# A change to a kernel

A Trainium2 kernel in Tile. Each change is traced through the code before it is run; then its result is given, and at the end why.

## The inputs

From the reference program:

~~~python
D_MODEL = 1024
BATCH = 1
SEQ = 1024
DEPTH = 1
GRID_W = 64
CTX_LEN = 256
HEAD_DIM = 64
N_Q_HEADS = 8
N_KV_HEADS = 2
GROUP = N_Q_HEADS // N_KV_HEADS
WINDOW = 128
BLOCK = 128
ROPE_THETA = 10000.0
N_FOURIER_GROUPS = 4
FOURIER_GROUP_CH = 128
FOURIER_W = N_FOURIER_GROUPS * FOURIER_GROUP_CH
Q_W = N_Q_HEADS * HEAD_DIM
KV_W = N_KV_HEADS * HEAD_DIM
IN_W = Q_W + 2 * KV_W + FOURIER_W + 2 * D_MODEL
D_FF = 2816
CONV_WIDTH = 3
EPS = 1e-6
NEG = -1e30
kernel_name = "hybrid_swa_fnet_convffn_dit_block"
_drawn_inputs = setup_inputs
def setup_inputs(seed: int = 0) -> dict:
    key = jax.random.key(seed)
    ks = jax.random.split(key, 19)
    f32 = jnp.float32
    D = D_MODEL
    def nrm(k, shape, s):
        return jax.random.normal(k, shape, f32) * s
    return {
        'x': nrm(ks[0], (BATCH, SEQ, D), 1.0),
        'c': nrm(ks[1], (BATCH, D), 1.0),
        'ctx': nrm(ks[2], (BATCH, CTX_LEN, D), 1.0),
        'c_ctx': nrm(ks[3], (D,), 1.0),
        'w_mod': nrm(ks[4], (DEPTH, D, 6 * D), 0.5 * D ** -0.5),
        'b_mod': nrm(ks[5], (DEPTH, 6 * D), 0.01),
        'g_pre1': 1.0 + nrm(ks[6], (DEPTH, D), 0.05),
        'g_post1': 1.0 + nrm(ks[7], (DEPTH, D), 0.05),
        'g_pre2': 1.0 + nrm(ks[8], (DEPTH, D), 0.05),
        'g_post2': 1.0 + nrm(ks[9], (DEPTH, D), 0.05),
        'w_in': nrm(ks[10], (DEPTH, D, IN_W), D ** -0.5),
        'sink': nrm(ks[11], (DEPTH, N_Q_HEADS), 0.5),
        'w_pa': nrm(ks[12], (DEPTH, Q_W, D), Q_W ** -0.5),
        'w_pf': nrm(ks[13], (DEPTH, FOURIER_W, D), FOURIER_W ** -0.5),
        'w_out': nrm(ks[14], (DEPTH, D, D), D ** -0.5),
        'w_up': nrm(ks[15], (DEPTH, D, 2 * D_FF), D ** -0.5),
        'conv_w': nrm(ks[16], (DEPTH, CONV_WIDTH, D_FF), CONV_WIDTH ** -0.5),
        'conv_b': nrm(ks[17], (DEPTH, D_FF), 0.01),
        'w_down': nrm(ks[18], (DEPTH, D_FF, D), D_FF ** -0.5),
    }
def setup_inputs(seed=0):
    import zlib
    import numpy as np
    out = dict(_drawn_inputs(seed))
    spreads = {}
    factors = {'b_mod': 3.678,
     'g_pre1': 3.364,
     'g_post1': 3.702,
     'g_pre2': 2.998,
     'g_post2': 3.798,
     'sink': 64.0,
     'conv_b': 28.297}
    for name, (base, spread) in spreads.items():
        noise = np.random.default_rng([zlib.crc32(name.encode()), seed]).standard_normal(out[name].shape)
        drawn = base * np.exp(spread * noise) if base else spread * noise
        out[name] = __import__('jax').numpy.asarray(drawn.astype(out[name].dtype))
    for name, factor in factors.items():
        out[name] = (out[name] * factor).astype(out[name].dtype)
    return out
~~~

## The kernel

This version passes the check below. Parts that the changes do not touch are left out, as marked.

~~~python
import math
from contextlib import ExitStack
import numpy as np
import concourse.bass as bass
import concourse.tile as tile
from concourse import mybir
from concourse._compat import with_exitstack
F = mybir.dt.float32
R = mybir.dt.float32r
AF = mybir.ActivationFunctionType
ALU = mybir.AluOpType
AX = mybir.AxisListType
P = 128
D = 1024
S = 1024
# ... lines 16 to 30 left out
def block_kernel(ctx: ExitStack, tc: tile.TileContext, t: dict, out: bass.AP, dbg: dict):
# ... lines 32 to 48 left out
    store = nc.sync.dma_start
# ... lines 50 to 61 left out
    def mm3(ps, a, b, start, stop):
        (ah, al), (bh, bl) = a, b
        nc.tensor.matmul(ps, ah, bh, start=start, stop=False, skip_group_check=True)
        nc.tensor.matmul(ps, ah, bl, start=False, stop=False, skip_group_check=True)
        nc.tensor.matmul(ps, al, bh, start=False, stop=stop, skip_group_check=True)
# ... lines 67 to 79 left out
    sga_d, sgf_d = dscr("sga_d", [D, S]), dscr("sgf_d", [D, S])
    mf_d = dscr("mf_d", [D, S])
    x1_d = dscr("x1_d", [S, D])
    gt_d = dscr("gt_d", [2, P, D])
# ... lines 84 to 122 left out
    MOV = {"P1": "B11", "P2": "B21", "P3": "B22", "P4": "T4n", "P5": "T1", "P6": "T2", "P7": "T3"}
    OPS = ("B11", "B21", "T2", "T1", "T3", "T4n", "B22")
    def hb_tiles(hp, ops, n, ta="ha", tb="hb"):
# ... lines 126 to 131 left out
    def hb_puts(hb, o, srcs, eng=None):
        for i, ks in ((0, slice(0, 3)), (1, slice(3, 4))):
            for c, src in srcs.items():
                split(*(x[i][:, :, c * P:(c + 1) * P] for x in hb[o]), src.rearrange("p (k n) -> p k n", k=4)[:, ks, :], eng)
    def hb_part(hb, o, cs, k0, k1, eng=None):
        for c, src in cs.items():
            for i, (a, b) in enumerate(((0, 3), (3, 4))):
                a, b = max(a, k0), min(b, k1)
                if a < b:
                    split(*(x[i][:, a - 3 * i:b - 3 * i, c * P:(c + 1) * P] for x in hb[o]),
                          src[:, a * P:b * P].rearrange("p (k n) -> p k n", n=P), eng)
    def moving(hb):
        return {o: [[a[:, 0, :], a[:, 1, :], a[:, 2, :], b[:, 0, :]] for a, b in hb[o]] for o in hb}
# ... lines 145 to 156 left out
    def wino(pairs, items, psf, hooks, slots=False, seng=None):
# ... lines 158 to 211 left out
        def do_mm(j, p, ks=None):
            d, (_, _, nm, hb, nk) = st[j], pairs[j]
# ... lines 214 to 217 left out
            bh, bl = hb[MOV[p]]
# ... lines 219 to 274 left out
        def run2(k0, k1):
            for k in range(k0, k1):
# ... lines 277 to 311 left out
        def main(k):
# ... lines 313 to 315 left out
            after(k)
        def after(k):
            for fn in later.pop(k, ()):
                fn()
            if post.get(k):
                fn = post.pop(k)()
                if fn:
                    later.setdefault(k + 2, []).append(fn)
        def run(k0, k1):
            for k in range(k0, k1):
# ... lines 326 to 330 left out
            if k1 == m:
                after(m)
        def mm(k, ks=None):
            do_mm(*items[k], ks)
        def evac(k, late=False):
            post[k + 1] = do_evac(*items[k])
            if not late:
                after(k)
# ... lines 339 to 342 left out
        return run, lead, main, do_load, do_conv, do_add, mm, evac, after, st
    psA = pool("psA", 1, space=PSUM)
    def ps(name):
        return psA.tile([P, 512], F, tag="ps", name=name, bufs=8)
    for r0 in range(0, VROWS, P):
# ... lines 348 to 350 left out
        pv = ps(f"pv{r0}")
# ... lines 352 to 357 left out
    hb = hb_tiles(hbp, ("B11", "T1"), 4, "ga", "gb")
# ... lines 359 to 366 left out
    hraw = {}
# ... lines 368 to 432 left out
                eng.tensor_scalar(out=o, in0=i, scalar1=a, scalar2=b, op0=ALU.mult, op1=ALU.add)
    def x_turn(tk):
        pt[tk] = transpose8(xs[tk], ps, f"x{tk}")
    pt = {}
    def x_raw(tk):
        hraw[tk, 1] = s(f"hr{tk}1")
        copy(hraw[tk, 1], pt[tk][1])
    def x_first(tk, ks=range(4), kh=0, eng=None):
        if ks[0] == 0:
            hraw[tk, kh] = s(f"hr{tk}{kh}")
        affine(hraw[tk, kh], pt[tk][kh], kh, eng, ks)
    def x_second(tk, ks, eng):
        affine(hraw[tk, 1], hraw[tk, 1], 1, eng, ks)
    modp = {}
    sel0 = misc.tile([P, P], F, name="sel0")
    nc.vector.tensor_scalar_mul(sel0, ones, sel[:, 0:1])
    def mod_rows(q, ks):
        if ks[0] == 0:
            modp[q] = ps(f"mr{q}")
        for k in ks:
            g = k % 4 * 32
            nc.tensor.matmul(modp[q][g:g + 32, :], sv32[:, k, :], wms[q, k], start=k < 4, stop=k >= 4, skip_group_check=True)
    def mod_copy(q):
        rows = s(f"mc{q}")
        nc.vector.tensor_copy(rows, modp[q])
        modp[q] = rows
    def mod_turn(q):
        pm = ps(f"pm{q}")
        for i in range(4):
            nc.tensor.matmul(pm[:, 2 * i:2 * i + 2], modp[q][:, i * P:(i + 1) * P], sel, start=True, stop=True)
        modp[q] = pm
    def mod_vec(q):
        k0, ks = 2 * q, slice(2 * q, 2 * q + 2)
        for c in range(2):
            add(sx[:, c, ks], modp[q][:, c:4:2], vec[:, VSH1 + k0:VSH1 + k0 + 2])
            add(ax[:, c, ks], modp[q][:, 4 + c:8:2], vec[:, VSC1 + k0:VSC1 + k0 + 2])
            nc.vector.scalar_tensor_tensor(out=ax[:, c, ks], in0=ax[:, c, ks], scalar=1.0, in1=vec[:, VG1 + k0:VG1 + k0 + 2],
                                           op0=ALU.add, op1=ALU.mult)
    w_in = t["w_in"]
    ropet = [[misc.tile([P, 512], F, tag=f"rope{i}{h}", name=f"rope{i}{h}") for h in range(2)] for i in range(2)]
    def rope_load():
        for i in range(2):
            for h in range(2):
                load(out=ropet[i][h], in_=t["rope"][i, :, h * 512:(h + 1) * 512])
    SWAP = [(i + 16) % 32 for i in range(32)]
    def w_quads(w, c1, c2):
        def ld(key, q):
            c, kh = (c1, c2)[int(key[1]) - 1], int(key[2]) - 1
            load(out=q.rearrange("p (k c) -> p k c", k=4),
                 in_=w[kh * 512:(kh + 1) * 512, c:c + P].rearrange("(k p) c -> p k c", p=P))
        return ld
    def raw_evac(post, name):
        def ev(q, pst, sn):
            d = s(f"c{q}_{name}")
            if sn is None:
                copy(d, pst)
            else:
                add(d, pst, sn)
            return lambda: post(q // 10 - 1, q % 10 - 1, d)
        return ev
    def rope_split(src, h, name, dst, r):
        sh = s(f"sh{name}")
        nc.vector.stream_shuffle(sh, src, SWAP)
        mul(sh, sh, ropet[1][h], nc.gpsimd)
        mul(src, src, ropet[0][h])
        add(src, src, sh, nc.gpsimd)
        def done():
            hi, lo = s(f"rh{name}", R), s(f"rl{name}", R)
            split(hi, lo, src)
            for d, part in zip(dst, (hi, lo)):
                store(out=d[r:r + P, h * 512:(h + 1) * 512], in_=fbits(part))
        return done
    def post_kv(m, h, d):
        if m == 0:
            return rope_split(d, h, f"k{h}", (kh_d, kl_d), 0)
        store(out=v_d[:, h * 512:(h + 1) * 512], in_=d)
    def post_q(j):
        def post(m, h, d):
            return rope_split(d, h, f"q{j + m}{h}", (qh_d, ql_d), (j + m) * P)
        return post
# ... lines 513 to 519 stand in the diff
        def post(m, h, d):
            ft[j + m, h] = d
        return post
    mov = moving(hb)
    def w_in_pair(c1, c2, post, nm):
        return (w_quads(w_in, c1, c2), raw_evac(post, nm), nm, mov, 4)
    def g_pair(j):
        return w_in_pair(GA0 + j * P, GF0 + j * P, post_g(j), f"g{j}")
    pairs = []
    for j in range(6):
        pairs.append(g_pair(j))
        if j == 2:
            pairs.append(w_in_pair(K0, V0, post_kv, "kv"))
        if j in (2, 4):
            pairs.append(w_in_pair(Q0 + (j - 2) * P, Q0 + (j - 1) * P, post_q(j - 2), f"q{j - 2}"))
    pairs += [w_in_pair(F0 + j * P, F0 + (j + 1) * P, post_f(j), f"f{j}") for j in (0, 2)]
    pairs += [g_pair(j) for j in (6, 7)]
    items = wino_items(len(pairs), START)
    hooks = {}
# ... lines 539 to 554 stand in the diff
            for k in range(4):
                nc.tensor.matmul(pc[:, k:k + 1], rows[:, k * P:(k + 1) * P], sel[:, 0:1], start=True, stop=True)
            ks = slice(h * 4, h * 4 + 4)
            if w == 0:
                add(s2[:, ks], pc[:, :4], vec[:, VSH2 + h * 4:VSH2 + h * 4 + 4])
            else:
# ... lines 561 to 567 stand in the diff
    wmt, rowp = {}, {}
    def ada_load(g, ks, spare=True):
        for k in ks:
            if k < 6 and spare:
                if k % 3 == 0:
                    st_.append(hbp.tile([P, 3, 512], F, tag="ha", name=f"wa{g}{k}", bufs=10))
                wmt[g, k] = st_[-1][:, k % 3, :]
                load(out=wmt[g, k], in_=w_mod[k * P:(k + 1) * P, groups[g][0]:groups[g][0] + 512])
            else:
                wmt[g, k] = wm_load(k, groups[g][0])
    def ada_rows(g, half):
        if half == 0:
            rowp[g] = ps(f"ar{g}")
        for k in range(half * 4, half * 4 + 4):
            o = k % 4 * 32
            nc.tensor.matmul(rowp[g][o:o + 32, :], sv32[:, k, :], wmt[g, k], start=k < 4, stop=k >= 4, skip_group_check=True)
    def ada_copy(g):
# ... lines 585 to 599 stand in the diff
        ss = tiny(f"css{i}", 2, 8)
        for h in range(2):
            load(out=xt[h], in_=t["ctx"][i * P:(i + 1) * P, h * 512:(h + 1) * 512])
            junk = s(f"jc{i}{h}")
            nc.scalar.activation(out=junk, in_=xt[h], func=AF.Square, accum_out=ss[:, h:h + 1])
        r = rstd_of(ss, f"c{i}")
        for h in range(2):
            nc.vector.tensor_scalar_mul(xt[h], xt[h], r)
        cxt[i] = xt
    def ctx_turn(i):
        for kh, pt in enumerate(transpose8(cxt[i], ps, f"c{i}")):
            for k in range(4):
                kk = kh * 4 + k
                if i == 0 and k % 2 == 0:
                    hcr[kk // 2] = s(f"hcr{kk // 2}")
                o = (kk % 2) * L + i * P
                o, a, b = hcr[kk // 2][:, o:o + P], ax[:, 1, kk:kk + 1], sx[:, 1, kk:kk + 1]
                if kh == 0:
                    nc.scalar.activation(out=o, in_=pt[:, k * P:(k + 1) * P], func=AF.Identity, scale=a, bias=b)
                else:
                    nc.vector.tensor_scalar(out=o, in0=pt[:, k * P:(k + 1) * P], scalar1=a, scalar2=b, op0=ALU.mult, op1=ALU.add)
    def ctx_split():
        for j in range(4):
            hc[j] = (s(f"hch{j}", R), s(f"hcl{j}", R))
            split(*hc[j], hcr[j])
    fold = {}
    tu = small.tile([P, 12], F, tag="tu", name="tu")
    tu2 = small.tile([P, 8], F, tag="tu2", name="tu2")
    pt_ = small.tile([P, 16], F, tag="pt_", name="pt_")
    def fold_group(g):
        f0, f1 = ft[g, 0], ft[g, 1]
        for h in range(2):
            for e in range(2):
                o = g * 4 + h * 2 + e
                nc.vector.tensor_reduce(out=pt_[:, o:o + 1], in_=ft[g, h][:, e::2], op=ALU.add, axis=AX.X)
        o = g * 4
        sub(tu[:, g:g + 1], pt_[:, o:o + 1], pt_[:, o + 1:o + 2])
        sub(tu2[:, g:g + 1], pt_[:, o + 2:o + 3], pt_[:, o + 3:o + 4])
        add(tu[:, g:g + 1], tu[:, g:g + 1], tu2[:, g:g + 1])
        fe, fo = s(f"fe{g}"), s(f"fo{g}")
        add(fe[:, 1:], f0[:, 1:], f1[:, :0:-1], nc.gpsimd)
        sub(fo[:, 1:], f0[:, 1:], f1[:, :0:-1], nc.gpsimd)
        nc.vector.tensor_copy(tu[:, 4 + g:5 + g], fe[:, 256:257])
        nc.vector.tensor_copy(tu[:, 8 + g:9 + g], fo[:, 256:257])
        fold[g] = []
        for w, src in enumerate((fe, fo)):
            d = s(f"fd{g}{w}")
            for e, op in enumerate((add, sub) if w == 0 else (sub, add)):
                op(d[:, e * 256 + 1:e * 256 + 256], src[:, 1:256], src[:, 511:256:-1], nc.gpsimd if w else None)
                if w == 0:
                    op(d[:, e * 256:e * 256 + 1], f0[:, 0:1], f1[:, 0:1])
                else:
                    nc.vector.memset(d[:, e * 256:e * 256 + 1], 0.0)
            fold[g].append(d)
    NI = len(items)
    where = {it: k for k, it in enumerate(items)}
    NP = len(pairs)
    for g in range(4):
        at(where[NP - 4 + g // 2, "P3"] + 2 + g % 2, lambda g=g: fold_group(g))
    at(NI - 14, lambda: ctx_norm(0))
    at(NI - 13, lambda: ctx_norm(1))
    at(NI - 10, lambda: ctx_turn(0))
    at(NI - 8, lambda: ctx_turn(1))
    at(NI - 6, ctx_split)
    vT, dtr = [], {}
    def late_loads(i):
        if i == 0:
            c128.append(s("c128"))
            load(out=c128[0][:, :2 * P], in_=t["dftc"])
            alt.append(s("alt"))
            load(out=alt[0], in_=t["alt"].to_broadcast([P, 512]))
        elif i == 1:
            for j in range(4):
                wkv[j] = s(f"wkv{j}")
                load(out=wkv[j].rearrange("p (k c) -> p k c", k=2),
                     in_=w_in[j * 256:(j + 1) * 256, K0:K0 + 256].rearrange("(k p) c -> p k c", p=P))
        elif i == 2:
            for j in range(4):
                wr = wkv[j]
                wkv[j] = (s(f"wkvh{j}", R), s(f"wkvl{j}", R))
# ... lines 680 to 689 left out
    for i, k in enumerate((14, 11)):
        at(NI - k, lambda i=i: late_loads(i))
    run, lead, main, pre, conv, sums, mm, evac, after, st = wino(pairs, items, ps, hooks, seng=nc.vector)
    with tc.manual_schedule():
# ... lines 694 to 711 left out
        hb.update(hb_tiles(hbp, [o for o in OPS if o not in hb], 10))
        mov.update(moving(hb))
# ... lines 714 to 742 left out
        hb_part(hb, "B11", {c: hraw[c, 0] for c in (0, 2, 1, 3)}, 0, 2)
# ... lines 744 to 752 left out
            x_first(tk, (2, 3), 0, alt_(tk))
        mm(1, range(2))
        conv(2, "P1")
        hb_part(hb, "B11", {c: hraw[c, 0] for c in (0, 2, 1, 3)}, 2, 4)
        mm(2, range(2))
        mod_rows(2, range(8))
        ada_load(1, range(KT))
        mm(0, range(2, 4))
        mod_copy(2)
        mod_turn(2)
        mm(1, range(2, 4))
        mod_vec(2)
        engs = (nc.vector, None, None, nc.vector)
        b21 = {c: hraw[c, 1] for c in (0, 1, 3, 2)}
        for c in range(4):
            x_second(c, (0, 1), engs[c])
        mod_rows(3, range(4))
        mm(2, range(2, 4))
        mod_rows(3, range(4, 8))
        ada_load(2, range(KT))
        hb_part(hb, "B21", b21, 0, 2)
        conv(0, "P2")
        mod_copy(3)
        mod_turn(3)
        x_square(4)
        x_square(5)
        mod_vec(3)
        def turn(tk, kh):
            p_ = ps(f"ptx{tk}{kh}")
            for k in range(4):
                nc.tensor.transpose(p_[:, k * P:(k + 1) * P], xs[tk][kh][:, k * P:(k + 1) * P], ident)
            pt.setdefault(tk, {})[kh] = p_
        def t1(c, eng=None):
            sub(hraw[c, 0], hraw[c + 4, 0], hraw[c, 0], eng)
        for c in range(4):
            x_second(c, (2, 3), engs[c])
        hb_part(hb, "B21", b21, 2, 4)
        mm(3)
        x_norm(4)
        for tk in (4, 5):
            x_scale(tk, 0, nc.vector)
        conv(1, "P2")
        x_square(6)
        x_square(7)
        for tk in (4, 5):
            turn(tk, 0)
        conv(2, "P2")
        mm(4)
        x_norm(6)
        for tk in (6, 7):
            x_scale(tk, 0, nc.vector)
        for tk in (4, 5):
            x_first(tk, range(4), 0, alt_(tk))
        ada_rows(0, 0)
        for tk in (6, 7):
            turn(tk, 0)
        for tk in (6, 7):
            x_first(tk, range(4), 0, alt_(tk))
        mm(5)
        ada_rows(0, 1)
        for c in range(4):
            t1(c)
        sums(0, "S1")
        hb_puts(hb, "T1", {c: hraw[c, 0] for c in range(4)})
        conv(0, "P5")
        ada_copy(0)
        ada_load(3, range(KT))
        for tk in range(4, 8):
            x_scale(tk, 1, None)
        ada_rows(1, 0)
        ada_rows(1, 1)
        ada_copy(1)
        ada_load(4, range(KT))
        for tk in (4, 5):
            turn(tk, 1)
        for j in range(3):
            evac(j)
        for j in range(3, 6):
            evac(j, True)
        sums(1, "S1")
# ... lines 833 to 839 stand in the diff
        sums(2, "S1")
        conv(2, "P5")
        for tk in (6, 7):
            x_first(tk, range(4), 1)
        mm(7)
        ada_rows(2, 0)
        for j in range(3):
            sums(j, "S3")
            sums(j, "S2")
# ... lines 849 to 855 stand in the diff
        ada_copy(2)
# ... lines 857 to 883 stand in the diff
            sub(hraw[c, 0], hraw[c, 1], hraw[c, 0])
        for k in range(-12, 12):
# ... lines 886 to 897 stand in the diff
        for k in range(15, 17):
            lead(k)
            mm(k)
            evac(k)
    run(17, NI - 5)
    with tc.manual_schedule():
        lead(NI - 5)
        lead(NI - 4)
        mm(NI - 5)
        evac(NI - 5)
        for i in range(3, 5):
            late_loads(i)
        late_loads(2)
        mm(NI - 4)
        mm(NI - 3)
        evac(NI - 3)
        pkv = [ps(f"pkv{m}") for m in range(2)]
        for j in range(4):
            wh, wl = wkv[j]
            for k in range(2):
                for m in range(2):
                    o = k * 256 + m * P
                    mm3(pkv[m][:, :L], (wh[:, o:o + P], wl[:, o:o + P]), tuple(x[:, k * L:(k + 1) * L] for x in hc[j]),
                        j == 0 and k == 0, j == 3 and k == 1)
        c128, alt = c128[0], alt[0]
        ptu = ps("ptu")
        nc.tensor.matmul(ptu[:, :8], c128[:, :P], tu[:, :8], start=True, stop=True)
        nc.tensor.matmul(ptu[:, 8:12], c128[:, P:2 * P], tu[:, 8:12], start=True, stop=True)
        mm(NI - 2)
        mm(NI - 1)
        misc.release()
        hbp.release()
        mid = pool("mid", 1, side="right")
        miscA = pool("miscA", 1, side="left")
        def m2(name, dtype=F):
            return mid.tile([P, 512], dtype, tag="m", name=name, bufs=28)
        def mp(name, w, dtype=F):
            return mid.tile([P, 640], dtype, tag="p", name=name, bufs=12)[:, :w]
        def m4(name, dtype=F):
            return mid.tile([P, 1024], dtype, tag="l", name=name, bufs=6)
        dtab = {}
        def dft_table(w):
            for j in range(2):
                if w == 0:
                    hi, lo = m2(f"dth{w}{j}", R), m2(f"dtl{w}{j}", R)
                else:
                    hi, lo = mp(f"dth{w}{j}", 512, R), mp(f"dtl{w}{j}", 512, R)
                split(hi, lo, dtr[w, j])
                dtab[w, j] = (hi, lo)
        kst = []
        for kv in range(NKV):
            kt_ = m4(f"kst{kv}", R)
            load(out=fbits(kt_[0:64, :]), in_=kh_d[kv * 64:(kv + 1) * 64, :])
            load(out=fbits(kt_[64:128, :]), in_=kl_d[kv * 64:(kv + 1) * 64, :])
            kst.append(kt_)
        mask = miscA.tile([P, 1152], F, tag="mask", name="mask")
        load(out=mask, in_=t["mask"])
        snk = miscA.tile([P, NH], F, tag="snk", name="snk")
        load(out=snk, in_=t["sink"].to_broadcast([P, NH]))
        dft_table(0)
        kcs = s("kcs", R)
        split(kcs[:, :L], kcs[:, L:], pkv[0][:, :L])
        vcT = s("vcT")
        copy(vcT[:, :L], pkv[1][:, :L])
        tuo = small.tile([P, 12], F, tag="tuo", name="tuo")
        nc.vector.tensor_copy(tuo, ptu[:, :12])
        kc = m2("kc", R)
        for kv in range(NKV):
            load(out=fbits(kc[0:64, kv * L:(kv + 1) * L]), in_=fbits(kcs[kv * 64:(kv + 1) * 64, :L]))
            load(out=fbits(kc[64:128, kv * L:(kv + 1) * L]), in_=fbits(kcs[kv * 64:(kv + 1) * 64, L:]))
        for j in range(2):
            dtr[1, j] = s(f"dt1{j}")
            load(out=dtr[1, j], in_=t["dft"][1, j * P:(j + 1) * P, :])
        nsnk = miscA.tile([P, NH], F, tag="nsnk", name="nsnk")
        nc.vector.tensor_scalar_mul(nsnk, snk, -1.0)
        after(NI - 2)
        evac(NI - 2)
        after(NI - 1)
        evac(NI - 1)
        after(NI)
        psA.release()
    psB = pool("psB", 1, space=PSUM)
    def ps1(name, tag="ps", bufs=2):
        return psB.tile([P, 512], F, tag=tag, name=name, bufs=bufs)
    vst = {}
    def v_stack(i, src):
        pv = ps1(f"pvs{i}", "pt")
        for k in range(2):
            nc.tensor.transpose(pv[:, k * P:(k + 1) * P], src[:, k * P:(k + 1) * P], ident)
        vt = m2(f"vst{i}", R)
        hi = vt.rearrange("p (b x d) -> p b x d", b=4, x=2)
        pvv = pv[:, :256].rearrange("p (b d) -> p b d", b=4)
        copy(hi[:, :, 0, :], pvv)
        sub(hi[:, :, 1, :], pvv, fbits(hi[:, :, 0, :]))
        vst[2 * i] = (vt, 0)
        vst[2 * i + 1] = (vt, 2 * P)
    four, chan = {}, {}
    def dft_chan(g):
        chan[g] = []
        for w in range(2):
            pa_ = ps1(f"pab{g}{w}", "pt")
            for j in range(4):
                nc.tensor.matmul(pa_[:, j * P:(j + 1) * P], fold[g][w][:, j * P:(j + 1) * P], c128[:, w * P:(w + 1) * P], start=True, stop=True)
            hi, lo = s(f"abh{g}{w}", R), s(f"abl{g}{w}", R)
            split(hi, lo, pa_)
            chan[g].append((hi, lo))
    pqs = {}
    def dft_pos(g, wide=False):
        if wide:
            pp = psB.tile([P, 1024], F, tag="ss", name=f"ppq{g}", bufs=2)
            pq = pqs[g] = [pp[:, :512], pp[:, 512:]]
        else:
            pq = pqs[g] = [ps1(f"ppq{g}{w}") for w in range(2)]
        for w in range(2):
            for e in range(2):
                for j in range(2):
                    c, cs = e * 2 + j, slice(e * 256, e * 256 + 256)
                    mm3(pq[w][:, cs], tuple(x[:, c * P:(c + 1) * P] for x in chan[g][w]), tuple(x[:, cs] for x in dtab[w, j]), j == 0, j == 1)
    def dft_out(g):
        pq = pqs[g]
        tmp = s(f"ftm{g}")
        o0, o1 = s(f"fr0{g}"), s(f"fr1{g}")
        for w, e in ((0, 0), (1, 1)):
            cs = slice(e * 256, e * 256 + 256)
            m = 4 + 4 * w + g
            nc.vector.scalar_tensor_tensor(out=tmp[:, cs], in0=alt[:, :256], scalar=tuo[:, m:m + 1], in1=pq[w][:, cs], op0=ALU.mult, op1=ALU.add)
        sub(o0[:, 0::2], tmp[:, :256], pq[1][:, :256])
        sub(o0[:, 1::2], pq[0][:, 256:], tmp[:, 256:])
        add(o1[:, 510:0:-2], tmp[:, 1:256], pq[1][:, 1:256])
        add(o1[:, 511::-2], pq[0][:, 256:], tmp[:, 256:])
        nc.vector.tensor_copy(o1[:, 0:1], tuo[:, g:g + 1])
        for h, o in ((0, o0), (1, o1)):
            four[g, h] = (s(f"fh{g}{h}", R), s(f"fl{g}{h}", R))
            split(*four[g, h], o, None if g == 3 else nc.gpsimd)
    aT = {(kv, h): m4(f"aT{kv}{h}") for kv in range(NKV) for h in range(2)}
    def att_load(b, kv):
        nm = f"{b}{kv}"
        qs = []
        for i, src in enumerate((qh_d, ql_d)):
            q_ = miscA.tile([P, 512], R, tag="q", name=f"qs{nm}{i}", bufs=6)
            for half in range(2):
                load(out=fbits(q_[half * 64:half * 64 + 64, :]).rearrange("p (g q) -> p g q", g=GRP),
                     in_=src[kv * 256:(kv + 1) * 256, b * P:(b + 1) * P].rearrange("(g d) q -> d g q", d=HD))
            qs.append(q_)
        return qs
    class Unit:
        def __init__(self, b, kv):
            self.b, self.kv, self.nm = b, kv, f"{b}{kv}"
            self.k0, self.k1 = max(0, b - 1), min(NT, b + 2)
            self.nl = (self.k1 - self.k0) * P
            self.w = self.nl + L
            mo = P if b == 0 else 0
            self.mk = mask[:, 640:640 + self.w] if b == NT - 1 else mask[:, mo:mo + self.w]
            self.tiles = list(range(self.k0, self.k1)) + [8, 9]
            self.qs = att_load(b, kv)
            self.pt, self.parts = {}, {}
        def score(self, g):
            lo = 512 - self.nl
            if g == 0:
                self.mx = tiny(f"mx{self.nm}", 4, 16)
            ssc = psB.tile([P, 1024], F, tag="ss", name=f"ss{self.nm}{g}", bufs=2)
            for i in range(2):
                nc.tensor.matmul(ssc[:, lo:512], self.qs[i][:, g * P:(g + 1) * P], kst[self.kv][:, self.k0 * P:self.k1 * P], start=i == 0, stop=i == 1)
# ... lines 1061 to 1115 left out
    def pf_load(i):
        j, h = divmod(i, 2)
        if j < KT:
# ... lines 1119 to 1121 left out
            load(out=pfs[i], in_=sgf_d[j * P:(j + 1) * P, h * 512:(h + 1) * 512])
# ... lines 1123 to 1126 left out
    def pf_tile(i, ks):
# ... lines 1128 to 1133 left out
        if ks[-1] == 3:
            mul(pfs[i], pfp[i], pfs[i])
            store(out=mf_d[j * P:(j + 1) * P, h * 512:(h + 1) * 512], in_=pfs[i])
# ... lines 1137 to 1170 left out
    def pa_load(j, h, alloc):
        pal[j, h] = (alloc(f"sga{j}{h}"), alloc(f"mf{j}{h}"))
        for x, src in zip(pal[j, h], (sga_d, mf_d)):
# ... lines 1174 to 1267 left out
    def ps(name):
        return psC.tile([P, 512], F, tag="ps", name=name, bufs=8)
# ... lines 1270 to 1278 left out
    def wo_load(k, h):
        raw = s(f"wor{k}{h}")
        load(out=raw, in_=t["w_out"][k * P:(k + 1) * P, h * 512:(h + 1) * 512])
        if h == 0:
            if k == 0:
                w0 = [hbl.tile([P, 3, 512], R, tag="ha", name=f"w0a{i}", bufs=4)[:, j, :] for i in range(4) for j in range(3)]
                w0s.extend(w0 + [hbl.tile([P, 1, 512], R, tag="hb", name=f"w0b{i}", bufs=4)[:, 0, :] for i in range(4)])
# ... lines 1286 to 1289 left out
    for i, (j, h) in enumerate(PA):
        if i % 2 == 0 and 4 <= i // 2 + 4 < KT:
            paw[i // 2 + 4] = merge_w(t["w_pa"], i // 2 + 4, "pa")
        if i >= EARLY:
            pa_tile(j, h, ps(f"pa{j}{h}"))
# ... lines 1295 to 1298 left out
    for h in range(2):
        load(out=G1[h], in_=gt_d[0, :, h * 512:(h + 1) * 512])
    def y_mm(tk, h, ks=range(KT)):
        if ks[0] == 0:
            yp[tk] = ps(f"y{tk}{h}")
# ... lines 1304 to 1312 left out
    def x1_store(tk):
        for h in range(2):
            store(out=x1_d[tk * P:(tk + 1) * P, h * 512:(h + 1) * 512], in_=xr[tk][h])
# ... lines 1316 to 1345 left out
    def y_turn(tk):
        pt[tk] = transpose8([zn[tk, h] for h in range(2)], ps, f"z{tk}")
# ... lines 1348 to 1366 left out
    CH = [(0, HF % 3)] + [(c, 3) for c in range(HF % 3, HF, 3)]
# ... lines 1368 to 1373 left out
    def g_store(f, p, *parts):
        c, k = place[f % HF]
        for d, x in zip(g_d[c, p], parts):
            store(out=d[:, :, k * P:(k + 1) * P].rearrange("m p t -> p m t"), in_=x.rearrange("p (m t) -> p m t", t=P))
# ... lines 1378 to 1428 left out
    def d_load(c, kh, n):
        k0, nk = CH[c]
        res = []
        for k in range(nk):
            raw = s(f"wd{c}{kh}{n}{k}")
            r = (kh * HF + k0 + k) * P
# ... lines 1435 to 1437 left out
    def d_place(c, o):
        slot = (c * 7 + OPS.index(o)) % 9
        parts = []
        for i in range(2):
# ... lines 1442 to 1445 left out
            else:
                hp, n = (hbl, 4) if slot == 7 and i == 0 else (hbp, 10)
                parts.append([hp.tile([P, 1, 512], R, tag="hb", name=f"d{o}{c}{i}{k}", bufs=n)[:, 0, :] for k in range(3)])
        dmov[c][o] = parts
    def d_prep(c, jl):
# ... lines 1451 to 1464 left out
        def split_at(i, o, n, k):
            at(i, lambda: put(o, n, k))
            at(i + 1, lambda: put_low(o, n, k))
        first = c == 0
        for i, a in zip((-4, -2, -1, 0, 2) if first else (-10, -8, -7, -5, 1),
                        (("11", 0, 0), ("21", 1, 0), ("12", 0, 1), ("22", 1, 1), ("21b", 1, 0))):
            at(i0 + i, lambda a=a: ld(*a))
        for k in range(nk):
# ... lines 1473 to 1475 left out
            at(i0 + e + k, lambda k=k: diff("11", "12", "11", k, nc.gpsimd))
            at(i0 + e + 1 + k, lambda k=k: diff("T2", "22", "11", k))
            at(i0 + e + 2 + k, lambda k=k: diff("12", "22", "12", k, nc.gpsimd))
            split_at(i0 + (5 if first else 2) + k, "T2", "T2", k)
            split_at(i0 + (7, 5)[not first] + k, "T1", "11", k)
            at(i0 + 6 + k, lambda k=k: diff("T2", "21b", "T2", k, nc.gpsimd))
            split_at(i0 + (9, 8)[not first] + k, "T3", "12", k)
            split_at(i0 + 11 + k, "T4n", "T2", k)
# ... lines 1484 to 1498 left out
    def d_store(i, n):
        store(out=out[i * P:(i + 1) * P, n * 512:(n + 1) * 512], in_=yd[i, n])
# ... lines 1501 to 1542 left out
    hb = hb_tiles(hbl, ("B11", "B21"), 4)
    mov = moving(hb)
# ... lines 1545 to 1559 left out
    def load_g2():
        for h in range(2):
            G2.append(s(f"G2{h}"))
            load(out=G2[h], in_=gt_d[1, :, h * 512:(h + 1) * 512])
    at(pos[NF - 1, "P3"] + 6, swap_misc)
    at(pos[NF + 12, "P1"], load_g2)
    run, ahead, flush, due, pre, conv, sums, mm, evac, st = wino(pairs, items, ps, hooks, True)
    with tc.manual_schedule():
        for tk in range(NT):
# ... lines 1569 to 1598 left out
            if 3 <= tk:
                hb_puts(hb, "B11", {tk - 3: h2[tk - 3, 0]})
                hb_puts(hb, "B21", {tk - 3: h2[tk - 3, 1]}, nc.gpsimd)
# ... lines 1602 to 1607 left out
        hb.update(hb_tiles(hbp, OPS[2:], 10))
        mov.update(moving(hb))
# ... lines 1610 to 1638 left out
        hb_puts(hb, "T1", {0: h2[0, 0], 1: h2[1, 0]})
# ... lines 1640 to 1646 left out
        hb_puts(hb, "T1", {2: h2[2, 0], 3: h2[3, 0]})
# ... lines 1648 to 1670 left out
        hb_puts(hb, "T2", {c: h2[c, 0] for c in range(4)})
# ... lines 1672 to 1680 left out
        hb_puts(hb, "T3", {c: h2[c + 4, 0] for c in range(4)})
# ... lines 1682 to 1691 left out
        hb_puts(hb, "T4n", {c: h2[c, 0] for c in range(4)})
        hb_puts(hb, "B22", {c: h2[c + 4, 1] for c in range(4)})
# ... lines 1694 to 1763 left out
def _arrays(a):
# ... lines 1765 to 1769 left out
    rows = np.stack([b[2], a["g_post1"].reshape(D), b[5], a["g_post2"].reshape(D)])
    out = {
# ... lines 1772 to 1774 left out
        "w_down": a["w_down"].reshape(FF, D), "vecs": vecs, "rows": rows,
# ... lines 1776 to 1789 left out
~~~

## The check

Each version is built for the chip and then run in the instruction-level simulator with its race detector on. The run must end, and the outputs must be finite and agree with the reference within bounds. A version can fail by a data race, a semaphore race, a deadlock, NaN or inf, wrong values, a read of memory that it has not written, or a refusal by the build. The simulator fills memory that was never written with NaN and refuses most reads of bytes that still belong to an earlier tile. Tile gives a tile its slot at its first write; tiles of one tag take their slots in the order in which the code first writes them, while other ready work may be reordered; a deadlock over slots is found when the kernel is built. The race detector takes semaphore waits and drains, with what follows from them, as order. Queue order serves between TensorE's matmuls and transposes, except in the row-tile case below; on another engine it does not order a compute instruction's write after an earlier compute instruction's read, whatever the distance. It also counts as data races, when nothing orders them, two engines on one PSUM bank and 32-partition quadrant, reads included; two matmuls from different row tiles of one tiling mode into one bank and quadrant; and two Pool instructions in which different Q7 cores both read or both write the same 16 partitions, the cores being counted from each operand's start partition. A wait on an engine's compute instruction covers its earlier compute instructions. Most reads of SBUF or PSUM bytes last written under another tensor's name are refused, padding included.

## Change 1, to the kernel above

~~~diff
--- before.py
+++ after.py
@@ -513,7 +513,7 @@
     def post_g(j):
         def post(m, h, d):
             nc.scalar.activation(out=d, in_=d, func=AF.Sigmoid)
-            store(out=(sga_d, sgf_d)[m][j * P:(j + 1) * P, h * 512:(h + 1) * 512], in_=d)
+            return lambda: store(out=(sga_d, sgf_d)[m][j * P:(j + 1) * P, h * 512:(h + 1) * 512], in_=d) and None
         return post
     ft = {}
     def post_f(j):
@@ -539,16 +539,21 @@
     def at(k, *fns):
         hooks.setdefault(k, []).extend(fns)
     def gate_rows(i, h):
-        def done(rows):
-            pg = ps(f"pg{i}{h}")
-            nc.tensor.matmul(pg, sel0, rows, start=True, stop=True)
+        def fetch():
             bt, gp = s(f"bt{i}{h}"), s(f"gp{i}{h}")
             load(out=bt, in_=t["rows"][2 * i:2 * i + 1, h * 512:(h + 1) * 512].to_broadcast([P, 512]))
             load(out=gp, in_=t["rows"][2 * i + 1:2 * i + 2, h * 512:(h + 1) * 512].to_broadcast([P, 512]))
+            gtr[i, h] = bt, gp
+        def done(rows):
+            bt, gp = gtr[i, h]
+            pg = ps(f"pg{i}{h}")
+            nc.tensor.matmul(pg, sel0, rows, start=True, stop=True)
             add(bt, pg, bt)
             mul(bt, bt, gp)
-            store(out=gt_d[i, :, h * 512:(h + 1) * 512], in_=bt)
-        return done
+        def keep():
+            store(out=gt_d[i, :, h * 512:(h + 1) * 512], in_=gtr[i, h][0])
+        return fetch, done, keep
+    gtr = {}
     def col_vec(w, h):
         def done(rows):
             pc = ps(f"pc{w}{h}")
@@ -561,7 +566,7 @@
                 add(a2[:, ks], pc[:, :4], vec[:, VSC2 + h * 4:VSC2 + h * 4 + 4])
                 nc.vector.scalar_tensor_tensor(out=a2[:, ks], in0=a2[:, ks], scalar=1.0, in1=vec[:, VG2 + h * 4:VG2 + h * 4 + 4],
                                                op0=ALU.add, op1=ALU.mult)
-        return done
+        return None, done, None
     groups = [((c0 * 2 + h) * 512, done) for c0, f in ((2, lambda h: gate_rows(0, h)), (3, lambda h: col_vec(0, h)),
                                                        (4, lambda h: col_vec(1, h)), (5, lambda h: gate_rows(1, h)))
               for h, done in ((h, f(h)) for h in range(2))]
@@ -585,15 +590,21 @@
         rows = s(f"ac{g}")
         copy(rows, rowp[g])
         rowp[g] = rows
-    def ada_done(g):
-        groups[g][1](rowp[g])
+    def ada_done(k, g):
+        fetch, done, keep = groups[g][1]
+        if fetch:
+            at(k, fetch)
+            at(k + 6, keep)
+        at(k + 3, lambda: done(rowp[g]))
+    for g in range(6):
+        ada_done(17 + 2 * g, g)
     for g in (6, 7):
-        k0 = 20 + (g - 6) * 10
+        k0 = 28 + (g - 6) * 10
         for k in range(KT):
             at(k0 + k, lambda g=g, k=k: ada_load(g, (k,), False))
         at(k0 + 8, lambda g=g: ada_rows(g, 0))
         at(k0 + 12, lambda g=g: (ada_rows(g, 1), ada_copy(g)))
-        at(k0 + 15, lambda g=g: ada_done(g))
+        ada_done(k0 + 13, g)
     hcr, hc, cxt, wkv = {}, {}, {}, {}
     def ctx_norm(i):
         xt = [s(f"cx{i}{h}") for h in range(2)]
@@ -833,7 +844,6 @@
         conv(1, "P5")
         for tk in (4, 5):
             x_first(tk, range(4), 1)
-        ada_done(0)
         mm(6)
         for tk in (6, 7):
             turn(tk, 1)
@@ -849,7 +859,6 @@
         conv(0, "P6")
         mm(8)
         ada_rows(2, 1)
-        ada_done(1)
         for c in range(4):
             sub(hraw[c, 0], hraw[c + 4, 1], hraw[c, 0])
         hb_puts(hb, "T2", {c: hraw[c, 0] for c in range(4)})
@@ -857,27 +866,24 @@
         ada_load(5, range(KT))
         ada_rows(3, 0)
         ada_rows(3, 1)
-        ada_done(2)
-        ada_copy(3)
         conv(1, "P6")
         conv(2, "P6")
+        ada_copy(3)
         mm(9)
         ada_rows(4, 0)
-        ada_done(3)
-        for j in range(4, 7):
+        for j in range(4, 9):
             after(j)
         evac(9)
         for c in range(4):
             sub(hraw[c + 4, 0], hraw[c + 4, 1], hraw[c + 4, 0])
         mm(10)
         ada_rows(4, 1)
-        ada_copy(4)
         hb_puts(hb, "T3", {c: hraw[c + 4, 0] for c in range(4)})
         mm(11)
         ada_rows(5, 0)
-        ada_done(4)
         for j in range(3):
             conv(j, "P7")
+        ada_copy(4)
         evac(10)
         evac(11)
         for c in range(4):
@@ -886,12 +892,11 @@
             lead(k)
         mm(12)
         ada_rows(5, 1)
-        ada_copy(5)
+        hb_puts(hb, "T4n", {c: hraw[c, 0] for c in range(4)})
         mm(13)
         mm(14)
-        ada_done(5)
-        hb_puts(hb, "T4n", {c: hraw[c, 0] for c in range(4)})
         hb_puts(hb, "B22", {c: hraw[c + 4, 1] for c in range(4)})
+        ada_copy(5)
         for k in range(12, 15):
             lead(k)
             evac(k)
~~~

### Trace

1. The diff, hunk by hunk.
 - `post_g`: the store of `d` into `sga_d`/`sgf_d` becomes a returned lambda. Touches an `s` tile and DRAM scratch.
 - `gate_rows`: one closure becomes `fetch`, `done` and `keep`, joined by the dict `gtr`. Touches `bt`, `gp`, one `ps` bank `pg` and `gt_d`.
 - `col_vec`: returns `None, done, None`.
 - `ada_done(k, g)`: registers hooks at k, k+3 and k+6. Groups 0 to 5 start at 17+2g; groups 6 and 7 move to k0 = 28 and 38.
 - Start block: the calls `ada_done(0)` to `ada_done(5)` go, `ada_copy(3)`, `(4)` and `(5)` move later, `after(j)` covers 4 to 8, and the `T4n` puts move up past `mm(13)`.

2. How a returned function is run. `after(k)` first runs `later.pop(k, ())`. Then, for a stored post, it does `fn = post.pop(k)()` and `if fn: later.setdefault(k + 2, []).append(fn)`. `evac(k)` sets `post[k + 1]` and calls `after(k)` unless late. So item k's post runs in `after(k + 1)`, and whatever that post returns runs in `after(k + 3)`. `raw_evac` returns `lambda: post(...)`, which passes the result of `post_g` through, as it already does for the `done` of `rope_split`. The new lambda parses as `lambda: (store(...) and None)`; the caller in `later` ignores its value, so the `and None` is harmless.

3. A middle trip. A gate item evacuated at k = 41 has its Sigmoid in `after(42)` and its store in `after(44)`. `run` steps every k, so the store is traced after the Sigmoid. `d` stays live until then, and Tile orders the DMA after the ACTIVATE through the same tile. No race arises here.

4. The first trips. Items 3, 4 and 5 are evacuated with `evac(j, True)`, giving posts 4, 5 and 6. Their deferred functions sit at 6, 7 and 8. The old loop `range(4, 7)` would have missed 7 and 8; the new `range(4, 9)` pops both, and `evac(9)` follows with `after(9)`. The start is covered.

5. The last trips. Does every deferred gate store get its `after`? The pair count: six `g_pair(j)`, one `kv`, two `q`, two `f`, two more `g`, so 13 pairs. At seven products each, NI = 91. The last pairs come from `pairs += [g_pair(j) for j in (6, 7)]`, so the tail posts are gate posts.

6. The tail by hand, with NI = 91. `evac(88)` (NI−3) sets post 89 and calls `after(88)`. Later come `after(89)`, which runs post 89 and files its store at 91; `evac(89)`, which sets post 90 and repeats `after(89)`; `after(90)`, which runs post 90 and files its store at 92; `evac(90)`, which sets post 91 and repeats `after(90)`; and `after(91)`, which pops later 91, runs post 91 and files its store at 93. The next line is `psA.release()`. No `after(92)` or `after(93)` follows in the printed tail, and the diff adds none. A function filed at NI+1 or NI+2 is never called.

7. Could posts 90 and 91 be empty? The body of `do_evac` is left out. Yet the closing `after(NI)` exists to run post NI, and the last product of the last pair has to complete an output quadrant, or the product would serve nothing. At least the last item therefore yields a `post_g` call. Before the change the store was traced inside that call and nothing was lost. `rope_split` never met the problem, because its `kv` and `q` pairs end well before the tail. The `wino` of the second half is a fresh closure, made by a new `wino(...)` call, so nothing printed there drains the old `later`.

8. Who reads the missing bytes? `pf_load` does `load(out=pfs[i], in_=sgf_d[j * P:(j + 1) * P, h * 512:(h + 1) * 512])` for j < KT, and `pa_load` reads `(sga_d, mf_d)` for its (j, h). Rows 896 to 1023 (j = 7) belong to `g_pair(7)`. A quadrant of [128, 512] in one of these tensors has no writer: `post_g` is the only printed place that stores into `sga_d` and `sgf_d`. The loads therefore fetch DRAM that was never written, which the simulator holds as NaN. The gate then enters `mul(pfs[i], pfp[i], pfs[i])` or the later merge.

9. `gate_rows` ordering. For g = 0, `fetch` is at 17, `done` at 20 and `keep` at 23. `run(17, NI - 5)` starts at 17 and covers these hooks. `gtr` is bound before any hook runs, and `fetch` fills it before `done` reads it. For g = 7, fetch is 51, done 54 and keep 57, below NI−5 = 86. `rowp[7]` is copied at 38+12 = 50, before 54. The lambdas bind `g` as a function argument, so there is no late-binding slip. `add(bt, pg, bt)` has one PSUM input, which the Trainium skill allows for VectorE. This closes.

10. `col_vec` groups 2 to 5 are done at 24, 26, 28 and 30, with fetch `None` skipped by `if fetch`. `a2` and `s2` belong to the second half. `gt_d` is loaded into `G1` and `G2` long after the stores at 23 and 25 and those of groups 6 and 7 at 47 and 57. This closes too.

11. PSUM and slots. `ada_copy(4)` now follows `ada_rows(5, 0)`, so `rowp[4]` and `rowp[5]` are live together with items 10 and 11, within `bufs=8` as far as printed. The six `rows` tiles stay in `s` slots from the start block until hooks 20 to 30, and the gate tiles stay two steps longer. The depth of `s` is left out, so a slot deadlock at build stays possible but unshown.

12. `T4n` puts moved up: they read `hraw[c, 0]` after the `sub` that writes it and before the `B22` puts. The moved lines touch separate operand tiles. Nothing is found.

13. Weighing. The lost stores of step 6 follow on every schedule, since the calls are never traced. They leave part of `sga_d` or `sgf_d` unwritten, and a later load reads it. A slot deadlock would come first but has no printed support. The NaN that follows is a consequence of reading unwritten DRAM, so the forecast is a read of memory never written, with a NaN report as the nearest alternative.

Verdict before the run: it reads memory that it has not written, or goes out of bounds (chance of passing: 6 in 100).

### Result

The version produced NaN or inf.

~~~text
NonfiniteError: sgf_d_79 has 65536 nan elements, 100%
~~~

## Trying a fix

Steps 6 to 8 found the mechanism: the 65536 NaN elements of `sgf_d_79` are one unwritten 128×512 quadrant. The tail must call `after(NI + 1)` and `after(NI + 2)`. It also skips `after(NI - 4)`, where post NI-6 would file a store, so that slot needs popping too.

~~~diff
--- before.py
+++ after.py
@@ -915,4 +915,5 @@
         late_loads(2)
         mm(NI - 4)
+        after(NI - 4)
         mm(NI - 3)
         evac(NI - 3)
@@ -981,4 +982,6 @@
         evac(NI - 1)
         after(NI)
+        after(NI + 1)
+        after(NI + 2)
         psA.release()
     psB = pool("psB", 1, space=PSUM)
~~~

Posts NI-1 and NI file their stores at NI+1 and NI+2, and both keys are now popped before `pf_load` and `pa_load` are traced. The call for NI-4 should find no post, since the passing version never ran one there. Three gate tiles stay live slightly longer, and the depth of `s` is left out. A slot deadlock, or an unwritten `gt_d` that the first fault hid, remains possible but less likely than a pass. Chance of passing: 82 in 100.

The patched version passed the check.

The patched version passes, though it was not run on a chip. The patch cures the fault: the filed stores are now issued before their readers, and the deferral is kept. The run tests the three added calls only together, so which key held the reported block, whether other blocks were lost, and whether `after(NI - 4)` is needed, stays unproven; that its post is empty is inferred past the left-out `do_evac`.

## Why change 1 failed

`after(k)` files what a post returns under `k + 2`, so each deferred store needs a later `after(k + 2)`; the rule comes from the printed code. Before the change `post_g` stored inside the post itself, so the missing calls cost nothing. A chip run (not run) would be harmed: the store is absent from the program, so the load takes whatever DRAM held.

The trace in hindsight. Step 6 decided the cause, with step 8 naming the reader. Step 13 put a read of memory never written first and a NaN report second; the run reported NaN, from unwritten bytes of `sgf_d`. Step 6 began at `evac(88)` and so missed a third skipped key, 87: `evac(86)` calls only `after(86)`, and no `after(87)` is printed; whether a store was filed there is not shown. Step 7 rested on the left-out `do_evac`; the message supports it without naming the item. Step 4 called the start covered, though no `after(3)` is printed; the patched version adds none there and passes, so nothing needed was lost. The slot doubt of step 11 closes: the program was built, and the patched version keeps that start block.

To carry over. When work that a callback did at once becomes a function returned to a keyed queue, list every key it can be filed under and check that the code later drains each one, gaps in the hand-written parts as well as keys past the end.
